# A change to a kernel

A Trainium2 kernel in raw Bass. Each change is traced through the code before it is run; then its result is given, and at the end why.

## The inputs

From the reference program:

~~~python
D_MODEL = 2048
BATCH = 1
SEQ = 256
DEPTH = 1
DEC_BATCH = 8
DEC_SEQ = 16
PAST_LEN = 256
CHUNK = 64
SWA_WIDTH = D_MODEL // 2
GLA_WIDTH = D_MODEL - SWA_WIDTH
SWA_HEAD_DIM = 64
SWA_HEADS = SWA_WIDTH // SWA_HEAD_DIM
SWA_KV_HEADS = max(1, SWA_HEADS // 8)
SWA_GROUP = SWA_HEADS // SWA_KV_HEADS
WINDOW = 128
WINDOW_CHUNKS = WINDOW // CHUNK
BAND = (WINDOW_CHUNKS + 1) * CHUNK
GLA_HEADS = 4
GLA_DV = GLA_WIDTH // GLA_HEADS
GLA_DK = GLA_DV // 2
GLA_GATE_RANK = 16
GLA_GATE_NORM = 16.0
GLA_BLOCK = 16
N_GROUPS = 4
EXPERTS_PER_GROUP = 8
N_EXPERTS = N_GROUPS * EXPERTS_PER_GROUP
TOP_K = 2
EXPERT_HIDDEN = D_MODEL // 4
MOE_BLOCK = 128
N_MOD = 6
EPS = 1e-6
NEG_INF = -1e30
IN_SIZES = (SWA_HEADS * SWA_HEAD_DIM, SWA_KV_HEADS * SWA_HEAD_DIM, SWA_KV_HEADS * SWA_HEAD_DIM,
            GLA_HEADS * GLA_DK, GLA_HEADS * GLA_DK, GLA_HEADS * GLA_DV, GLA_HEADS * GLA_DV,
            GLA_GATE_RANK)
D_IN = sum(IN_SIZES)
~~~

The reference program's inputs, by name, type and shape:

~~~text
x_prompt: float32 [1, 256, 2048]
x_sample: float32 [8, 16, 2048]
cache_swa_k: float32 [1, 8, 128, 2, 64]
cache_swa_v: float32 [1, 8, 128, 2, 64]
state_gla: float32 [1, 8, 4, 128, 256]
c_prompt: float32 [1, 2048]
c_sample: float32 [8, 2048]
g_mix_norm: float32 [1, 2048]
g_ffn_norm: float32 [1, 2048]
w_ada: float32 [1, 2048, 12288]
b_ada: float32 [1, 12288]
w_in: float32 [1, 2048, 4368]
attn_sinks: float32 [1, 16]
w_gla_gate: float32 [1, 16, 512]
b_gla_gate: float32 [1, 512]
g_gla_norm: float32 [1, 256]
w_out: float32 [1, 2048, 2048]
w_router_group: float32 [1, 2048, 4]
b_router_group: float32 [1, 4]
w_router_expert: float32 [1, 2048, 32]
b_router_expert: float32 [1, 32]
w_expert_gate: float32 [1, 32, 2048, 512]
w_expert_up: float32 [1, 32, 2048, 512]
w_expert_down: float32 [1, 32, 512, 2048]
g_final: float32 [2048]
~~~

## The kernel

This version passes the check below. Parts that the changes do not touch are left out, as marked.

~~~python
from contextlib import ExitStack
import concourse.bass as bass
from concourse import mybir
from concourse.alu_op_type import AluOpType as ALU
ACT = mybir.ActivationFunctionType
AX = mybir.AxisListType
F32 = mybir.dt.float32
I32 = mybir.dt.int32
U32 = mybir.dt.uint32
P = 128
D = 2048
KC = D // P
NT = 3
TOK = NT * P
NMOD = 6
# ... lines 16 to 19 left out
NE, GRP, EPG = 32, 4, 8
# ... lines 21 to 23 left out
QN = 512
# ... lines 25 to 28 left out
PRE = 8
RING = 12
# ... lines 31 to 33 left out
U_OUT = U_V + 16
U_MOE = U_OUT + 16
UE = 12
def wait_count(eng, sem, n):
    if not isinstance(n, int) or n > 0:
        eng.wait_ge(sem, n)
def peeled(eng, body, times, chain=None, per=0):
# ... lines 41 to 52 stand in the diff
    def __call__(self, ins):
        ins.then_inc(self.sem, 1)
        self.n += 1
        self.eng.wait_ge(self.sem, self.extra + self.n)
# ... lines 57 to 59 left out
    def wait(self):
        self.eng.wait_ge(self.sem, self.extra + self.n)
    def loop_from_one(self, per):
        self.n -= per
    def enter(self, i, per):
        self.at, self.per, self.extra = self.n, per, i * per
    def leave(self, times):
        assert self.n - self.at == self.per, (self.n - self.at, self.per)
        self.n, self.extra = self.at + times * self.per, 0
def encoder_step(nc, A, O):
    with ExitStack() as ctx:
        def sb(name, shape, dt=F32):
            return ctx.enter_context(nc.sbuf_tensor(name, shape, dt))
        def sem(name):
            return ctx.enter_context(nc.semaphore(name))
        ring = sb("ring", [P, RING * D])
        xbuf = sb("xbuf", [P, NT * D])
        hbuf = sb("hbuf", [P, KC * TOK])
        zbuf = sb("zbuf", [P, 16 * TOK])
        dbuf = sb("dbuf", [P, 2 * D])
        kva = sb("kva", [P, NT, 256])
        modr = sb("modr", [P, NMOD, QN])
# ... lines 82 to 87 left out
        ident = sb("ident", [P, P])
        tri_lt = sb("tri_lt", [P, P])
        ones = sb("ones", [P, P])
# ... lines 91 to 94 left out
        token = sb("token", [P, NT, 1])
        pair = sb("pair", [P, NT, 2])
        half = sb("half", [P, 1])
        half_off = sb("half_off", [P, 1])
        stat = sb("stat", [P, 64])
        rs = sb("rs", [P, 3, 4])
# ... lines 101 to 106 stand in the diff
        ov_f = hbuf[0:1, 4096:5120]
        ov_i = sb("ov_i", [1, 64], I32)
        cur = sb("cur", [P, 8, 1], I32)
        gcur, scur, ocur_i = cur[:, 0:2, :], cur[:, 2:4, :], cur[:, 4, :]
        ocur = stat[:, 56:60].unsqueeze(2)
        bank = [ctx.enter_context(nc.psum_tensor(f"bank{i}", [P, QN], F32)) for i in range(8)]
        h2_dram = nc.dram_tensor("h2_rows", (2 * TOK, D // 2), F32, kind="Internal").ap()
        y_dram = nc.dram_tensor("y_rows", (4 * TOK, D // 2), F32, kind="Internal").ap()
        mod_dram = nc.dram_tensor("mod_rows", (4, 9, D), F32, kind="Internal").ap()
        slots_dram = nc.dram_tensor("slot_table", (NE * TOK + P, 1), I32, kind="Internal").ap()
# ... lines 117 to 135 left out
        after = arena[:, 6272:6400]
# ... lines 137 to 148 left out
        PT = dbuf[:, 3072:4096].rearrange("p (u n) -> p u n", u=2)
# ... lines 150 to 169 left out
        kflat = kva[:, :, :].rearrange("p t c -> p (t c)")
        wr = kflat[:, 0:576].rearrange("p (k c) -> p k c", k=KC)
        br = kflat[:, 576:612]
        gbc = dbuf[:, :].rearrange("p (q c) -> p q c", q=2)
# ... lines 174 to 180 left out
        mods_free = modr[:, 0:3, :].rearrange("p m c -> p (m c)")
        rank_hot = mods_free[:, 0:384].rearrange("p (t q s) -> p t q s", t=NT, q=2)
        pick_val = mods_free[:, 512:896].rearrange("p (t q a e) -> p t q a e", t=NT, q=2, a=2)
        x1_parts = stat[:, 8:20].rearrange("p (t b) -> p t b", t=NT)
        xg = [zbuf[:, 1024 * u:1024 * u + 1024] for u in range(2)]
        xeT = [zbuf[:, 2048 + 1024 * u:3072 + 1024 * u].rearrange("p (c q s) -> p c q s", c=8, q=2)
               for u in range(2)]
        ysb = [zbuf[:, 4096 + 1024 * u:5120 + 1024 * u] for u in range(2)]
        sg = [hbuf[:, 256 * u:256 * u + 256] for u in range(2)]
        hid = [hbuf[:, 512 + 256 * u:768 + 256 * u] for u in range(2)]
# ... lines 191 to 199 stand in the diff
        pick_sb, mod_t = sem("pick_sb"), sem("mod_t")
        brow_in, brow_ps, bcol_sb, part_sb, ab_sb = (sem(n) for n in ("brow_in", "brow_ps", "bcol_sb", "part_sb", "ab_sb"))
        ident_ready, gate_zero, consts = sem("ident_ready"), sem("gate_zero"), sem("consts")
# ... lines 203 to 211 left out
        lg_ps, lg_ln, lg_sb = sem("lg_ps"), sem("lg_ln"), sem("lg_sb")
        cum_ps, cum_exp, qk_sb, a_ps, a_sb = sem("cum_ps"), sem("cum_exp"), sem("qk_sb"), sem("a_ps"), sem("a_sb")
        suf_ps, suf_exp, kk_sb, go_ps, gla_consts = sem("suf_ps"), sem("suf_exp"), sem("kk_sb"), sem("go_ps"), sem("gla_consts")
# ... lines 215 to 238 stand in the diff
        ch_v, ch_a, ch_p, ch_r = sem("ch_v"), sem("ch_a"), sem("ch_p"), sem("ch_r")
        w_ada, w_in, w_out = A["w_ada"][0], A["w_in"][0], A["w_out"][0]
        ada_v = w_ada.rearrange("(k p) (m c) -> p k m c", p=P, m=NMOD)
        in_v = w_in.rearrange("(k p) c -> p k c", p=P)
        out_v = w_out.rearrange("(k p) c -> p k c", p=P)
        eg_v = A["w_expert_gate"][0].rearrange("e (g p c) f -> p e g (c f)", g=2, c=8)
# ... lines 245 to 248 left out
        yout = [O["y_prompt"][0, 0:P, :], O["y_prompt"][0, P:2 * P, :],
                O["y_sample"].rearrange("b t d -> (b t) d")]
        y_rows = y_dram.rearrange("(k t p g) c -> t p k (g c)", k=2, t=NT, g=2)
        h2_rows = h2_dram.rearrange("(t p g) c -> t p (g c)", t=NT, g=2)
        ORDER = (2, 0, 1)
# ... lines 254 to 259 stand in the diff
        def slot_step(hf):
            for s in range(26):
                if 2 + 38 * s // 26 == hf:
# ... lines 263 to 272 left out
        block = ctx.enter_context(nc.Block())
        @block.sync
        def _(sp):
            sp.dma_start(crow[0:1, :], A["c_prompt"]).then_inc(c_in, 16)
            sp.dma_start(crow[1:9, :], A["c_sample"]).then_inc(c_in, 16)
            for t in range(2):
                sp.dma_start(x[:, t, :], A["x_prompt"][0, t * P:(t + 1) * P, :]).then_inc(x_in[t], 16)
            sp.dma_start(x[:, 2, :], A["x_sample"].rearrange("b t d -> (b t) d")).then_inc(x_in[2], 16)
            sp.dma_start(brow[0:32, :], A["b_ada"][0, 0:2 * D].rearrange("(k c) -> k c", c=P)).then_inc(brow_in, 16)
            sp.dma_start(brow[32:48, :], A["g_mix_norm"][0].rearrange("(k c) -> k c", c=P)).then_inc(brow_in, 16)
# ... lines 283 to 315 left out
            for i in range(28):
                n = U_T + i
                c = (QN, COL_QB, COL_QB + QN, COL_VB + 2 * QN, COL_VB + 3 * QN, COL_VB, COL_VB + QN)[i // 4]
                fetch_w(n, in_v[:, 4 * (i % 4):4 * (i % 4) + 4, c:c + QN], quad(w_slot(n)))
                for a in range(ada_by(i), ada_by(i + 1)):
                    fetch_row(a)
            for i in range(16):
                n, c = U_OUT + i, QN * (i // 4)
# ... lines 324 to 334 stand in the diff
                    if first:
                        if j < 4:
                            last = max(n for n in range(U_MOE) if w_slot(n) in (j, j + 1))
                            sp.wait_ge(unit_used, last + 1)
                        elif j == PRE:
                            sp.wait_ge(h2_v, 12)
                            sp.wait_ge(h2_out[1], 16)
                        else:
                            sp.wait_ge(h2T_ps, 8)
                            sp.wait_ge(h2_out[0], 16)
                    else:
                        sp.wait_ge(unit_used, U_MOE + UE * (e - 1) + j + 2)
                    half_v = (eg_v, eu_v, ed_v)[j // 4][:, bass.ds(e, 1), j % 4 // 2, :]
                    sp.dma_start(unit_pair(j), half_v.rearrange("p e f -> p (e f)")).then_inc(loaded[j], 16)
            for j in (4, 6):
                sp.wait_ge(kv_ps, 12)
                sp.wait_ge(sp_out, 16)
                sp.wait_ge(s_st[1], 64)
                sp.dma_start(unit_pair(j), eu_v[:, 0, j // 2 - 2, :]).then_inc(loaded[j], 16)
# ... lines 354 to 370 stand in the diff
            g = nc.gpsimd
            link(g.memset(ident[:, :], 0.0))
            link(g.affine_select(out=ident[:, :], in_=ident[:, :], compare_op=ALU.not_equal, fill=1.0, base=0,
                                 pattern=[[-1, P]], channel_multiplier=1))
            link(g.memset(stat[:, :], 0.0))
            g.memset(stat[:, 45:46], EPS).then_inc(ident_ready, 1)
# ... lines 377 to 474 left out
            g.affine_select(out=after, in_=after, compare_op=ALU.is_gt, fill=0.0, base=0,
                            pattern=[[-1, P]], channel_multiplier=1).then_inc(gla_consts, 1)
            pool.wait_ge(mods, 5)
            for q in range(4):
                g.dma_start(mod_dram[:, :, QN * q:QN * q + QN].rearrange("m r c -> r m c"),
                            modr[32 * q:32 * q + 9, 2:6, :]).then_inc(mod_out, 16)
# ... lines 481 to 486 left out
            g.dma_start(wr[:, :, 0:GRP], A["w_router_group"][0].rearrange("(k p) c -> p k c", p=P)).then_inc(router_in, 16)
            g.dma_start(wr[:, :, GRP:], A["w_router_expert"][0].rearrange("(k p) c -> p k c", p=P)).then_inc(router_in, 16)
            g.dma_start(br[:, 0:GRP], A["b_router_group"].broadcast_to([P, GRP])).then_inc(router_in, 16)
            g.dma_start(br[:, GRP:], A["b_router_expert"].broadcast_to([P, NE])).then_inc(router_in, 16)
            def spread_rows(prompt, sample, m, signal):
                row = mod_dram[m]
                if len(prompt.shape) == 3:
                    row = row.rearrange("r (b c) -> r b c", b=4)
                g.dma_start(prompt, row[0:1].broadcast_to([P] + list(prompt.shape[1:]))).then_inc(signal, 16)
# ... lines 496 to 501 stand in the diff
            g.dma_start(O["gla_state_prompt"][0, 0].rearrange("h k v -> k h v"),
                        state.rearrange("p (h v) -> p h v", h=GH)).then_inc(sp_out, 16)
            for u in range(2):
                pool.wait_ge(s_new, 4 * u + 8)
# ... lines 506 to 509 left out
            pool.wait_ge(s_new, 12)
            spread_rows(*gain_rows, 2, norm_in)
            spread_rows(*shift_rows, 1, norm_in)
            for i, t in enumerate(ORDER):
                pool.wait_ge(h2_v, 4 * i + 4)
                g.dma_start(h2_rows[t], h2[t]).then_inc(h2_out[t], 16)
            pool.wait_ge(unit_used, U_MOE)
# ... lines 517 to 525 left out
            def gather(idx, u):
                settle(0)
                g.indirect_dma_start(xg[u], None, h2_dram, bass.IndirectOffsetOnAxis(idx.bitcast(U32), 0),
                                     bounds_check=rows_max, oob_is_err=False).then_inc(gat[u], 16)
            def scatter(idx, u):
                settle(1)
                g.indirect_dma_start(y_dram, bass.IndirectOffsetOnAxis(idx.bitcast(U32), 0), ysb[u], None,
                                     bounds_check=pairs_max, oob_is_err=False).then_inc(sct[u], 16)
            def column(out, tab, c):
                link(g.tensor_copy(out, tab[:, bass.ds(c, 1)]))
# ... lines 536 to 552 stand in the diff
                    pool.wait_ge(y_v, 2 * i + (u + 1))
                    pool.wait_ge(y_a, 2 * i + (u + 1))
                    column(scur[:, u, :], stab, 2 * i + u)
# ... lines 556 to 591 stand in the diff
        def _(pe):
            mm, tr = nc.tensor.matmul, nc.tensor.transpose
# ... lines 594 to 600 left out
            tr(bank[6][:, 128:176], brow, ident[0:48, 0:48]).then_inc(brow_ps, 1)
# ... lines 602 to 609 left out
            def landed_w(n):
                pe.wait_ge(loaded[w_slot(n)], landing["w", n])
                return unit(w_slot(n))
            def landed_a(n):
                pe.wait_ge(loaded[a_slot(n)], landing["a", n])
# ... lines 615 to 1043 left out
            pe.wait_ge(x1, 5)
# ... lines 1045 to 1057 left out
            pe.wait_ge(x1, 6)
# ... lines 1059 to 1061 left out
            pe.wait_ge(hot_sb, 1)
            table(2)
            pe.wait_ge(hot_sb, 2)
            table(0)
# ... lines 1066 to 1072 stand in the diff
                for c in range(8):
                    last = tr(bank[c // 4][:, (c % 4) * P:(c % 4 + 1) * P], rows[:, c, :], ident[:, :])
                last.then_inc(eT_ps, 1)
            def expert_landed(j, e):
                j -= j % 2
                pe.wait_ge(loaded[j], 16 * loads[j] + 16 + e * 16)
            def up(u, e, t_need):
                pe.wait_ge(eT_v, t_need)
                pe.wait_ge(eT_a, t_need)
                for j in range(8):
                    expert_landed(j, e)
                    w = unit(j).rearrange("p (k f) -> p k f", k=4)
                    for kk_ in range(4):
                        k = 4 * (j % 4) + kk_
                        for q in range(2):
                            last = mm(bank[2 + u][64 * q:64 * q + 64, 256 * (j // 4):256 * (j // 4) + 256],
                                      xeT[u][:, k % 8, k // 8, :], w[:, kk_, 256 * q:256 * q + 256],
                                      start=(k == 0), stop=(k == KC - 1))
                    last.then_inc(unit_used, 1)
            def hidden_T(u, e):
                pe.wait_ge(hid_sb, e + 1)
                units = hid[u].rearrange("p (n c) -> p c n", c=2)
                for c in range(2):
                    last = tr(bank[4][:, c * P:(c + 1) * P], units[:, c, :], ident[:, :])
                last.then_inc(hT_ps, 1)
            def down(u, e):
                pe.wait_ge(hT_sb, e + 1)
                if isinstance(e, int) and e == 0:
                    pe.wait_ge(ov_rdy, 1)
                wait_count(pe, y_v, e)
                wait_count(pe, y_a, e)
                for k in range(4):
                    expert_landed(8 + k, e)
                    for n in range(2):
                        for q in range(2):
                            last = mm(bank[5 + n][64 * q:64 * q + 64, :], hidT[u][:, k % 2, k // 2, :],
# ... lines 1109 to 1121 stand in the diff
            n_over = pe.value_load(ov_i[0:1, 0:1], min_val=0, max_val=NOVER)
# ... lines 1123 to 1134 stand in the diff
            af = nc.scalar.activation
            cp = nc.scalar.copy
            def inv_rms(sq, n_done, cols, out, n, root=rs):
                act.wait_ge(sq, n_done)
                af(root[:, 0, out], stat[:, cols], ACT.Ln, scale=1.0 / n, bias=stat[:, 45:46]).then_inc(rlog, 1)
                rcount[0] += 1
                act.wait_ge(rlog, rcount[0])
                af(root[:, 0, out], root[:, 0, out], ACT.Exp, scale=-0.5).then_inc(rstd, 1)
# ... lines 1143 to 1145 left out
            af(ctmp.rearrange("p k r -> p (k r)"), bank[5][:, 0:9 * KC], ACT.Exp, scale=-1.0).then_inc(c_exp, 1)
            for t in range(NT):
                act.wait_ge(x_in[t], 16)
# ... lines 1149 to 1152 left out
                af(hbuf[:, 0:D], x[:, t, :], ACT.Square, accum_out=stat[:, t:t + 1]).then_inc(xsq, 1)
# ... lines 1154 to 1189 left out
            def probs_copy(r):
# ... lines 1191 to 1193 left out
                src, dst = bank[6], PT[:, r % 2, :]
# ... lines 1195 to 1202 left out
            def values_copy(r):
                act.wait_ge(o_ps, r + 1)
                src = bank[4][:, 384:512]
# ... lines 1206 to 1261 left out
            def head_norms(t, p):
                n = 3 * p + t
                act.wait_ge(go_ps, n + 1)
                for hh in range(2):
                    last = af(ogsq[:, hh * DV:(hh + 1) * DV], bank[O_BANK[t]][:, hh * DV:(hh + 1) * DV], ACT.Square,
                              accum_out=hsum[:, 2 * n + hh:2 * n + hh + 1])
# ... lines 1268 to 1334 left out
            for n, G in enumerate(GROUPS):
                act.wait_ge(g_arg, n + 1)
                af(rt[:, G, 128:134], rt[:, G, 128:134], ACT.Exp).then_inc(g_exp, 1)
            def rows_copy(u, n):
                act.wait_ge(eT_ps, n + 1)
                cp(xeT[u][:, 4:8, :, :].rearrange("p c q s -> p (c q s)"), bank[1][:, :]).then_inc(eT_a, 1)
            def exp_gate(u, e):
                act.wait_ge(gu_ps_need(e)[0], gu_ps_need(e)[1])
                af(sg[u], bank[2 + u][:, 0:256], ACT.Exp, scale=-1.0).then_inc(gu_exp, 1)
# ... lines 1344 to 1392 stand in the diff
            v = nc.vector
            ts, tt, stt, cp = v.tensor_scalar, v.tensor_tensor, v.scalar_tensor_tensor, v.tensor_copy
# ... lines 1395 to 1423 left out
            for g in range(4):
                for m in range(2):
# ... lines 1426 to 1428 left out
                    src = bank[6][:, 36 * m:36 * m + 36].rearrange("p (c r) -> p c r", r=9)
# ... lines 1430 to 1656 left out
            gated_norm(1, 1)
            gated_norm(2, 1)
# ... lines 1659 to 1665 stand in the diff
                return tt(xs, xs, mul_tmp[:, t, :], ALU.add)
            for b in range(3):
                dve.wait_ge(unit_used, U_OUT + 4 * b + 4)
                if b:
                    dve.wait_ge(x1, b)
                for t in range(NT):
                    last = residual(t, b)
                last.then_inc(x1, 1)
            def normed_rows(i):
                t = ORDER[i]
                if i < 2:
                    dve.wait_ge(out_ps, i + 1)
                else:
                    dve.wait_ge(unit_used, U_MOE)
                dve.wait_ge(x1, 3 + i)
                residual(t, 3).then_inc(x1, 1)
                dve.wait_ge(x1sq, 10 + i)
                v.tensor_reduce(stat[:, t:t + 1], x1_parts[:, t, :], AX.X, ALU.add).then_inc(x1sum, 1)
# ... lines 1684 to 1759 left out
            cp(stat[:, 44:45], stat[:, 0:1]).then_inc(tabs, 1)
            link(stt(rt[:, :, 142:144], rt[:, :, 88:90], float(TOK), rt[:, :, 140:142], ALU.mult, ALU.add))
            link(cp(dest_i[:, :].rearrange("p (q t) -> p t q", q=2), rt[:, :, 142:144]))
            cp(stat[:, 43:44], stat[:, 0:1]).then_inc(dest_rdy, 1)
            def rows_copy(u, n):
                dve.wait_ge(eT_ps, n + 1)
                cp(xeT[u][:, 0:4, :, :].rearrange("p c q s -> p (c q s)"), bank[0][:, :]).then_inc(eT_v, 1)
            def hidden(u, e):
                dve.wait_ge(gu_exp, e + 1)
# ... lines 1769 to 1771 left out
                tt(hid[u], sg[u], bank[2 + u][:, 256:512], ALU.mult).then_inc(hid_sb, 1)
            def y_copy(u, e, sct_need):
                dve.wait_ge(unit_used, U_MOE + UE + e * UE)
                wait_count(dve, sct[u], sct_need)
                cp(ysb[u][:, 0:QN], bank[5][:, :]).then_inc(y_v, 1)
            rows_copy(0, 0)
            dve.wait_ge(g_exp, 2)
            group_sum, pair_sum, second = rt[:, :, 136], rt[:, :, 137], rt[:, :, 132]
            link(v.tensor_reduce(group_sum, rt[:, :, 128:132], AX.X, ALU.add))
            link(ts(pair_sum, second, 1.0, None, ALU.add))
# ... lines 1782 to 1788 stand in the diff
            for w in range(1, TOK // W):
                link(stt(ex, cnt, float(w * W), ex, ALU.is_gt, ALU.add))
# ... lines 1791 to 1803 left out
            link(v.tensor_reduce(res[:, 1 + NOVER:1 + 2 * NOVER], le, AX.X, ALU.add))
            o = res[:, 1 + NOVER:1 + 2 * NOVER]
            link(tt(o, iota_e[0:1, 0:NOVER], o, ALU.subtract))
            link(ts(o, o, 1.0, float(W), ALU.add, ALU.mult))
            link(stt(o, res[:, 1:1 + NOVER], float(TOK), o, ALU.mult, ALU.add))
# ... lines 1809 to 1859 stand in the diff
        "w_expert_down", "g_final"]
_OUTS = [("y_prompt", (1, 256, 2048)), ("y_sample", (8, 16, 2048)), ("swa_k_prompt", (1, 1, 128, 2, 64)),
# ... lines 1862 to 1880 left out
~~~

## The check

Each version is built for the chip and then run in the instruction-level simulator with its race detector on. The run must end, and the outputs must be finite and agree with the reference within bounds. A version can fail by a data race, a semaphore race, a deadlock, NaN or inf, wrong values, a read of memory that it has not written, or a refusal by the build. The simulator fills memory that was never written with NaN and refuses most reads of bytes that still belong to an earlier tile. The race detector takes semaphore waits and drains, with what follows from them, as order. Queue order serves between TensorE's matmuls and transposes, except in the row-tile case below; on another engine it does not order a compute instruction's write after an earlier compute instruction's read, whatever the distance. It also counts as data races, when nothing orders them, two engines on one PSUM bank and 32-partition quadrant, reads included; two matmuls from different row tiles of one tiling mode into one bank and quadrant; and two Pool instructions in which different Q7 cores both read or both write the same 16 partitions, the cores being counted from each operand's start partition. A wait on an engine's compute instruction covers its earlier compute instructions. Most reads of SBUF or PSUM bytes last written under another tensor's name are refused, padding included.

## Change 1, to the kernel above

~~~diff
--- before.py
+++ after.py
@@ -41,12 +41,13 @@
     body(0)
     if chain:
         chain.loop_from_one(per)
-    with eng.Fori(1, times) as i:
+    with eng.Fori(1, times - 1) as i:
         if chain:
             chain.enter(i, per)
         body(i)
         if chain:
-            chain.leave(times)
+            chain.leave(times - 1)
+    body(times - 1)
 class Chain:
     def __init__(self, eng, sem):
         self.eng, self.sem, self.n, self.extra, self.at = eng, sem, 0, 0, 0
@@ -101,6 +102,7 @@
         rt = low[:, 0:NT * 256].rearrange("p (t c) -> p t c", t=NT)
         gtab = sb("gtab", [P, NE + 1])
         stab = sb("stab", [P, NE])
+        slot_pair = sb("slot_pair", [P, 1])
         dest_i = sb("dest_i", [P, 2 * NT], I32)
         tok_i = sb("tok_i", [P, 2 * NT], I32)
         gate = sb("gate", [P, 2, NT])
@@ -191,9 +193,18 @@
         hidT = [hbuf[:, 1024 + 256 * u:1280 + 256 * u].rearrange("p (c q s) -> p c q s", c=2, q=2)
                 for u in range(2)]
         gfin = hbuf[:, 2048:4096]
+        gate_half = hbuf[:, 5120:6144]
+        iota_p = mods_free[:, 0:2 * TOK]
+        hot = mods_free[:, 2 * TOK + 128:3 * TOK + 128]
+        mods_late = modr[:, 3:6, :].rearrange("p m c -> p (m c)")
+        diag = mods_late[:, 0:768].rearrange("p (q t n) -> p q t n", q=2, t=NT)
+        gate_row = mods_late[:, 768:1536]
+        zero = modr[:, 5, :]
+        hot2 = kflat
+        y_prompt = zbuf[:, 4096:5120]
         yk = [ring[:, 4096 * t:4096 * t + 4096].rearrange("p (k d) -> p k d", k=2) for t in range(NT)]
         sqf = ring[:, 12288:14336]
-        loaded = [sem(f"loaded{s}") for s in range(RING)]
+        loaded = [sem(f"loaded{s}") if s < PRE or s % 2 == 0 else None for s in range(RING)]
         unit_used, ada_used = sem("unit_used"), sem("ada_used")
         x_in = [sem("x_in0"), sem("x_in1"), sem("x_in_s")]
         c_in, small_in, cache_in, bias_in = (sem(n) for n in ("c_in", "small_in", "cache_in", "bias_in"))
@@ -215,24 +226,26 @@
         silu_sb, qs_sb, past_ps, past_sb = sem("silu_sb"), sem("qs_sb"), sem("past_ps"), sem("past_sb")
         s_in = [sem("s_in0"), sem("s_in1")]
         s_st = [sem("s_st0"), sem("s_st1")]
-        kv_ps, s_new, inter, sp_out = sem("kv_ps"), sem("s_new"), sem("inter"), sem("sp_out")
+        kv_ps, s_new, sp_out = sem("kv_ps"), sem("s_new"), sem("sp_out")
         osq, r_exp, og_sb, ogT_ps, ogT_sb = sem("osq"), sem("r_exp"), sem("og_sb"), sem("ogT_ps"), sem("ogT_sb")
         mod_out, gate_in, norm_in, gbc_in, ffn_in = (sem(n) for n in ("mod_out", "gate_in", "norm_in", "gbc_in", "ffn_in"))
-        x_in2, x1, x1sq, x1sum = sem("x_in2"), sem("x1"), sem("x1sq"), sem("x1sum")
-        out_ps, h2_v, hot_sb, table_ps, count_ps = sem("out_ps"), sem("h2_v"), sem("hot_sb"), sem("table_ps"), sem("count_ps")
+        x1, x1sq, x1sum = sem("x1"), sem("x1sq"), sem("x1sum")
+        out_ps, h2_v, hot_sb, table_ps = sem("out_ps"), sem("h2_v"), sem("hot_sb"), sem("table_ps")
         h2_out = [sem("h2_out0"), sem("h2_out1"), sem("h2_out2")]
         h2T_ps, h2T_sb, logit_ps = sem("h2T_ps"), sem("h2T_sb"), sem("logit_ps")
         g_arg, g_exp, rank_rdy, rank_ps, dest_rdy = sem("g_arg"), sem("g_exp"), sem("rank_rdy"), sem("rank_ps"), sem("dest_rdy")
         slots_init, slots_set, tabs = sem("slots_init"), sem("slots_set"), sem("tabs")
-        ov_rdy, xg_zero, gfin_in = sem("ov_rdy"), sem("xg_zero"), sem("gfin_in")
+        ov_rdy, gfin_in = sem("ov_rdy"), sem("gfin_in")
         gat = [sem("gat0"), sem("gat1")]
         sct = [sem("sct0"), sem("sct1")]
         eT_ps, eT_v, eT_a = sem("eT_ps"), sem("eT_v"), sem("eT_a")
-        gu_ps, gu_exp, hid_sb, hT_ps, hT_sb = sem("gu_ps"), sem("gu_exp"), sem("hid_sb"), sem("hT_ps"), sem("hT_sb")
-        y_v, y_a, moe_done, y_gated = sem("y_v"), sem("y_a"), sem("moe_done"), sem("y_gated")
+        gu_exp, hid_sb, hT_ps, hT_sb = sem("gu_exp"), sem("hid_sb"), sem("hT_ps"), sem("hT_sb")
+        y_v, y_a, y_gated = sem("y_v"), sem("y_a"), sem("y_gated")
+        y_zero, gates_sb, diag_sb, rows_ps, hot_rdy, iota_rdy = (sem(n) for n in ("y_zero", "gates_sb", "diag_sb", "rows_ps", "hot_rdy", "iota_rdy"))
+        early, block_rdy, last_rdy, y2_rdy = sem("early"), sem("block_rdy"), sem("last_rdy"), sem("y2_rdy")
+        over_ps, over_x, late_ps = sem("over_ps"), sem("over_x"), sem("late_ps")
         yk_in = [sem("yk_in0"), sem("yk_in1"), sem("yk_in2")]
-        fin_rs, fin_mul = sem("fin_rs"), sem("fin_mul")
-        fin_sum, fin_sq, fin_rdy, fin_out = sem("fin_sum"), sem("fin_sq"), sem("fin_rdy"), sem("fin_out")
+        fin_sum, fin_rdy, fin_out = sem("fin_sum"), sem("fin_rdy"), sem("fin_out")
         rlog, rstd = sem("rlog"), sem("rstd")
         ocur_rdy = sem("ocur_rdy")
         ocur_in, router_in = sem("ocur_in"), sem("router_in")
@@ -254,6 +267,7 @@
         TR_BANKS = (6, 7, 0, 1)
         GROUPS = (slice(2, 3), slice(0, 2))
         LOGITS = {2: (2, 0), 0: (5, 0), 1: (5, 64)}
+        LATE_BANKS = ((0, 1, 2, 3), (4, 7, 5, 6), (0, 1, 2, 3))
         RANKS = {2: (3, 0), 0: (4, 0), 1: (4, 32)}
         O_BANK, ST_BANK, M_BANK = (3, 4, 7), (5, 6), (5, 6, 5)
         STEPS = [(t, 4 * half + m) for half in range(2) for t in range(2) for m in range(4)]
@@ -324,11 +338,11 @@
                 if i == 4:
                     sp.wait_ge(ogT_ps, 6)
                     sp.wait_ge(og_sb, 6)
-                    sp.dma_start(x[:, 0, :], A["x_prompt"][0, 0:P, :]).then_inc(x_in2, 16)
-                    sp.dma_start(x[:, 2, :], A["x_sample"].rearrange("b t d -> (b t) d")).then_inc(x_in2, 16)
+                    sp.dma_start(x[:, 0, :], A["x_prompt"][0, 0:P, :]).then_inc(x_in[0], 16)
+                    sp.dma_start(x[:, 2, :], A["x_sample"].rearrange("b t d -> (b t) d")).then_inc(x_in[2], 16)
                 if i == 8:
                     sp.wait_ge(kv_ps, 12)
-                    sp.dma_start(x[:, 1, :], A["x_prompt"][0, P:2 * P, :]).then_inc(x_in2, 16)
+                    sp.dma_start(x[:, 1, :], A["x_prompt"][0, P:2 * P, :]).then_inc(x_in[1], 16)
                 fetch_w(n, out_v[:, 4 * (i % 4):4 * (i % 4) + 4, c:c + QN], quad(w_slot(n)))
             def expert(e, first):
                 for j in (0, 2, 8, 10) if first else range(0, UE, 2):
@@ -354,17 +368,37 @@
             expert(0, True)
             with sp.Fori(1, NE) as e:
                 expert(e, False)
+            def rows_back(t):
+                sp.dma_start(yk[t], y_rows[t]).then_inc(yk_in[t], 16)
+            for t in range(NT):
+                sp.wait_ge(unit_used, U_MOE + UE * (NE - 1) + 2 * t + 2)
+                if t == 0:
+                    sp.wait_ge(sct[0], 16 * 16)
+                    sp.wait_ge(sct[1], 16 * 15)
+                rows_back(t)
             sp.wait_ge(ov_rdy, 1)
             n_over = sp.value_load(ov_i[0:1, 0:1], min_val=0, max_val=NOVER)
+            sp.wait_ge(yk_in[2], 16)
             with sp.If(n_over > 0):
+                sp.wait_ge(early, 2)
                 with sp.Fori(0, n_over) as i:
                     e = sp.value_load(ov_i[0:1, bass.ds(i + 1, 1)], min_val=0, max_val=NE - 1)
                     for j in range(0, UE, 2):
                         sp.wait_ge(unit_used, U_MOE + UE * (NE - 1) + UE * i + j + 2)
                         half_v = (eg_v, eu_v, ed_v)[j // 4][:, bass.ds(e, 1), j % 4 // 2, :]
                         sp.dma_start(unit_pair(j), half_v.rearrange("p e f -> p (e f)")).then_inc(loaded[j], 16)
+                sp.wait_ge(last_rdy, 1)
+                rows_back(2)
+                sp.wait_ge(yk_in[2], 32)
             with sp.Else():
                 sp.nop()
+            sp.nop().then_inc(y2_rdy, 1)
+            for t in range(NT):
+                for hh in range(2):
+                    c = slice(1024 * hh, 1024 * hh + 1024)
+                    sp.wait_ge(fin_rdy, 2 * t + hh + 1)
+                    sp.dma_start(yout[t][:, c], x[:, t, c]).then_inc(fin_out, 16)
+            sp.wait_ge(fin_out, 32 * NT)
         @block.gpsimd
         def _(pool):
             link = Chain(pool, ch_p)
@@ -496,6 +530,9 @@
                 for b in range(DEC_B):
                     g.dma_start(sample[DEC_T * b:DEC_T * b + DEC_T], row[b + 1:b + 2].broadcast_to([DEC_T] + list(sample.shape[1:]))).then_inc(signal, 16)
             pool.wait_ge(mod_out, 64)
+            link(g.memset(zero, 0.0))
+            g.dma_start(y_dram.rearrange("(p n) (b c) -> p (n b) c", p=P, c=QN),
+                        zero.unsqueeze(1).broadcast_to([P, 8 * NT, QN])).then_inc(y_zero, 16)
             pool.wait_ge(unit_used, U_OUT)
             spread_rows(gsb[:, :, 0, :], gsb[:, :, 1, :], 0, gate_in)
             pool.wait_ge(s_new, 4)
@@ -536,17 +573,20 @@
             column(gcur[:, 0, :], gtab, 0)
             gather(gcur[:, 0, :], 0)
             pool.wait_ge(logit_ps, NT)
+            g.iota(iota_p, [[1, 2 * TOK]], base=0, channel_multiplier=0,
+                   allow_small_or_imprecise_dtypes=True).then_inc(iota_rdy, 1)
             spread_rows(gbc[:, 0, :], gbc[:, 1, :], 3, gbc_in)
+            for q in range(2):
+                g.dma_start(gate_half[64 * q:64 * q + 64, :],
+                            mod_dram[3, 0:1, 1024 * q:1024 * q + 1024].broadcast_to([64, 1024])).then_inc(gbc_in, 16)
             pool.wait_ge(x1, 6)
             g.dma_start(gfin, A["g_final"].unsqueeze(0).broadcast_to([P, D])).then_inc(gfin_in, 16)
-            pool.wait_ge(slots_init, 16)
-            pool.wait_ge(dest_rdy, 1)
-            for c in range(2 * NT):
-                g.indirect_dma_start(slots_dram, bass.IndirectOffsetOnAxis(dest_i[:, c:c + 1].bitcast(U32), 0),
-                                     tok_i[:, c:c + 1], None).then_inc(slots_set, 16)
+            pool.wait_ge(y_zero, 16)
             pool.wait_ge(tabs, 2)
             def expert_rows(i):
                 for u in range(2):
+                    if isinstance(i, int) and 2 * i + u == NE - 1:
+                        return
                     wait_count(pool, eT_ps, 2 * i + u)
                     column(gcur[:, 1 - u, :], gtab, 2 * i + (u + 1))
                     gather(gcur[:, 1 - u, :], 1 - u)
@@ -556,36 +596,30 @@
                     scatter(scur[:, u, :], u)
             peeled(pool, expert_rows, NE // 2, link, 8)
             link.wait()
-            pool.wait_ge(gat[0], 16 * 17)
+            pool.wait_ge(gat[1], 16 * 16)
+            pool.wait_ge(sct[0], 16 * 16)
+            pool.wait_ge(sct[1], 16 * 15)
+            pool.wait_ge(slots_init, 16)
+            pool.wait_ge(dest_rdy, 1)
             pool.wait_ge(ov_rdy, 1)
-            pool.wait_ge(sct[0], 16 * 16)
-            pool.wait_ge(sct[1], 16 * 16)
-            pool.wait_ge(slots_set, 16 * 2 * NT)
             n_over = pool.value_load(ov_i[0:1, 0:1], min_val=0, max_val=NOVER)
             with pool.If(n_over > 0):
+                for c in range(2 * NT):
+                    g.indirect_dma_start(slots_dram, bass.IndirectOffsetOnAxis(dest_i[:, c:c + 1].bitcast(U32), 0),
+                                         tok_i[:, c:c + 1], None).then_inc(slots_set, 16)
+                pool.wait_ge(slots_set, 16 * 2 * NT)
                 with pool.Fori(0, n_over) as i:
-                    link.enter(i, 2)
+                    link.enter(i, 1)
                     at = pool.value_load(ov_i[0:1, bass.ds(i + 1 + NOVER, 1)], min_val=0, max_val=NE * TOK)
+                    pool.wait_ge(block_rdy, i + 1)
                     for q in range(2):
                         g.dma_start(cur[64 * q:64 * q + 64, 4, :], slots_dram[bass.ds(at, W), :]).then_inc(ocur_in, 16)
                     pool.wait_ge(ocur_rdy, i + 1)
                     gather(gcur[:, 0, :], 0)
-                    pool.wait_ge(y_v, NE + 1 + i)
-                    pool.wait_ge(y_a, NE + 1 + i)
-                    scatter(scur[:, 0, :], 0)
                     link.wait()
-                    pool.wait_ge(sct[0], 16 * 17 + 16 * i)
-                    pool.wait_ge(gat[0], 16 * 18 + 16 * i)
+                    pool.wait_ge(gat[0], 16 * 17 + 16 * i)
             with pool.Else():
                 pool.nop()
-            pool.nop().then_inc(moe_done, 1)
-            for t in range(NT):
-                pool.wait_ge(fin_rdy, t + 1)
-                if t < 2:
-                    g.tensor_tensor(x[:, t, :], x[:, t, :], gfin, ALU.mult).then_inc(fin_mul, 1)
-                    pool.wait_ge(fin_mul, t + 1)
-                g.dma_start(yout[t], x[:, t, :]).then_inc(fin_out, 16)
-            pool.wait_ge(fin_out, 16 * NT)
             pool.wait_ge(sp_out, 16)
             pool.wait_ge(kv_out, 64)
         @block.tensor
@@ -1066,7 +1100,7 @@
             table(1).then_inc(table_ps, 1)
             for j in range(NT):
                 last = mm(bank[6][:, 0:NE], ones[:, :], rt[:, ORDER[j], 96:128], start=(j == 0), stop=(j == NT - 1))
-            last.then_inc(count_ps, 1)
+            last.then_inc(table_ps, 1)
             def rows_T(u, e, gat_need):
                 pe.wait_ge(gat[u], gat_need)
                 rows = xg[u].rearrange("p (n c) -> p c n", c=8)
@@ -1109,13 +1143,32 @@
                                       unit(8 + k)[:, 1024 * q + QN * n:1024 * q + QN * n + QN],
                                       start=(k == 0), stop=(k == 3))
                     last.then_inc(unit_used, 1)
+            def gate_rows():
+                pe.wait_ge(diag_sb, 1)
+                for q, b in ((0, 3), (1, 7)):
+                    for t in range(NT):
+                        last = mm(bank[b][:, 128 + t * P:256 + t * P], ones[:, :], diag[:, q, t, :], start=True, stop=True)
+                    last.then_inc(rows_ps, 1)
+            def back_to_tokens(t, n, b, more):
+                r = slice(64 * (n // 2), 64 * (n // 2) + 64)
+                src = ysb[1] if t == 2 else y_prompt
+                if more:
+                    for k in range(2):
+                        mm(bank[b][:, :], diag[:, k, t, :], yk[t][:, k, QN * n:QN * n + QN], start=(k == 0), stop=False)
+                return mm(bank[b][:, :], hot[r, t * P:t * P + P], src[r, QN * (n % 2):QN * (n % 2) + QN],
+                          start=not more, stop=True)
             rows_T(0, 0, 16)
             def two_experts(i):
                 for u in range(2):
                     e = 2 * i + u
+                    if isinstance(i, int) and e == 1:
+                        pe.wait_ge(gates_sb, 1)
                     up(u, e, e + 1)
-                    rows_T(1 - u, e + 1, 16 * i + 16 * (1 + u))
+                    if not (isinstance(i, int) and e == NE - 1):
+                        rows_T(1 - u, e + 1, 16 * i + 16 * (1 + u))
                     hidden_T(u, e)
+                    if isinstance(i, int) and e == 0:
+                        gate_rows()
                     down(u, e)
             peeled(pe, two_experts, NE // 2)
             pe.wait_ge(ov_rdy, 1)
@@ -1123,12 +1176,26 @@
             with pe.If(n_over > 0):
                 with pe.Fori(0, n_over) as i:
                     e = i + NE
-                    rows_T(0, e + 1, 16 * 18 + 16 * i)
-                    up(0, e, e + 2)
+                    pe.wait_ge(block_rdy, i + 1)
+                    pe.wait_ge(hot_rdy, i + 1)
+                    for t in range(NT):
+                        for n in range(4):
+                            wait_count(pe, over_x, 12 * i + 4 * t + n)
+                            back_to_tokens(t, n, 7, False).then_inc(over_ps, 1)
+                    rows_T(0, e, 16 * 17 + 16 * i)
+                    up(0, e, e + 1)
                     hidden_T(0, e)
                     down(0, e)
             with pe.Else():
                 pe.nop()
+            pe.wait_ge(last_rdy, 1)
+            for t in range(NT):
+                if t == 2:
+                    pe.wait_ge(y2_rdy, 1)
+                for n in range(4):
+                    if t == 2:
+                        pe.wait_ge(fin_sum, n + 1)
+                    back_to_tokens(t, n, LATE_BANKS[t][n], t == 2).then_inc(late_ps, 1)
         @block.scalar
         def _(act):
             link = Chain(act, ch_a)
@@ -1344,49 +1411,68 @@
             def gu_ps_need(e):
                 return unit_used, U_MOE + 8 + e * UE
             def y_copy(u, e, sct_need):
-                act.wait_ge(hT_ps, e + 1)
-                cp(hidT[u].rearrange("p c q s -> p (c q s)"), bank[4][:, 0:256]).then_inc(hT_sb, 1)
                 act.wait_ge(unit_used, U_MOE + UE + e * UE)
                 wait_count(act, sct[u], sct_need)
                 cp(ysb[u][:, QN:2 * QN], bank[6][:, :]).then_inc(y_a, 1)
             for t in range(NT):
                 act.wait_ge(h2_out[t], 16)
             rows_copy(0, 0)
+            def gated(t):
+                act.wait_ge(yk_in[t], 16)
+                af(yk[t][:, 0, :], yk[t][:, 0, :], ACT.Copy, scale=gate[:, 0, t:t + 1]).then_inc(y_gated, 1)
+            def last_rows(e):
+                act.wait_ge(unit_used, U_MOE + UE + e * UE)
+                for n in range(2):
+                    last = cp(ysb[1][:, QN * n:QN * n + QN], bank[5 + n][:, :])
+                last.then_inc(y_a, 1)
+            def hidden_copy(u, e):
+                act.wait_ge(hT_ps, e + 1)
+                cp(hidT[u].rearrange("p c q s -> p (c q s)"), bank[4][:, 0:256]).then_inc(hT_sb, 1)
             def two_experts(i):
                 for u in range(2):
                     e = 2 * i + u
                     exp_gate(u, e)
-                    rows_copy(1 - u, e + 1)
-                    y_copy(u, e, 16 * i)
+                    if isinstance(i, int) and e == 0:
+                        rows_copy(1 - u, e + 1)
+                        hidden_copy(u, e)
+                        act.wait_ge(y_zero, 16)
+                        for q, b in ((0, 3), (1, 7)):
+                            act.wait_ge(rows_ps, q + 1)
+                            last = cp(gate_row[:, TOK * q:TOK * q + TOK], bank[b][:, 128:512])
+                        last.then_inc(gates_sb, 1)
+                        y_copy(u, e, 0)
+                    elif isinstance(i, int) and e == NE - 1:
+                        hidden_copy(u, e)
+                        gated(0)
+                        act.wait_ge(sct[1], 16 * 15)
+                        last_rows(e)
+                        gated(1)
+                    else:
+                        rows_copy(1 - u, e + 1)
+                        hidden_copy(u, e)
+                        y_copy(u, e, 16 * i)
             peeled(act, two_experts, NE // 2)
             act.wait_ge(ov_rdy, 1)
             n_over = act.value_load(ov_i[0:1, 0:1], min_val=0, max_val=NOVER)
             with act.If(n_over > 0):
                 with act.Fori(0, n_over) as i:
-                    rows_copy(0, i + NE + 1)
+                    rows_copy(0, i + NE)
                     exp_gate(0, i + NE)
-                    y_copy(0, i + NE, 16 * 16 + 16 * i)
+                    hidden_copy(0, i + NE)
+                    last_rows(i + NE)
             with act.Else():
                 act.nop()
-            act.wait_ge(moe_done, 1)
-            for t in range(NT):
-                nc.scalar.dma_start(yk[t], y_rows[t]).then_inc(yk_in[t], 16)
-            def gated(t):
-                act.wait_ge(yk_in[t], 16)
-                af(yk[t][:, 0, :], yk[t][:, 0, :], ACT.Copy, scale=gate[:, 0, t:t + 1]).then_inc(y_gated, 1)
-            gated(0)
-            gated(1)
-            for t in range(NT):
-                act.wait_ge(fin_sum, t + 1)
-                if t:
-                    act.wait_ge(fin_sq, t)
-                af(sqf, x[:, t, :], ACT.Square, accum_out=stat[:, t:t + 1]).then_inc(fin_sq, 1)
-                inv_rms(fin_sq, t + 1, slice(t, t + 1), slice(t, t + 1), D)
-                if t == 0:
-                    gated(2)
-                if t < 2:
-                    act.wait_ge(fin_rs, t + 1)
-                    af(x[:, t, :], x[:, t, :], ACT.Copy, scale=rs[:, 0, t:t + 1]).then_inc(fin_rdy, 1)
+            def late_squares(t):
+                for n in range(4):
+                    act.wait_ge(fin_sum, 4 * t + n + 1)
+                    act.wait_ge(x1sq, 12 + 4 * t + n)
+                    af(sqf[:, 0:QN], x[:, t, QN * n:QN * n + QN], ACT.Square, accum_out=x1_parts[:, t, n:n + 1]).then_inc(x1sq, 1)
+            late_squares(0)
+            late_squares(1)
+            inv_rms(x1sum, 4, slice(0, 1), slice(0, 1), D)
+            inv_rms(x1sum, 5, slice(1, 2), slice(1, 2), D)
+            late_squares(2)
+            inv_rms(x1sum, 6, slice(2, 3), slice(2, 3), D)
         @block.vector
         def _(dve):
             link = Chain(dve, ch_v)
@@ -1659,7 +1745,8 @@
             for n in range(8):
                 sample_states(n)
             dve.wait_ge(gate_in, 144)
-            dve.wait_ge(x_in2, 48)
+            for t in range(NT):
+                dve.wait_ge(x_in[t], 32)
             def residual(t, b):
                 xs = x[:, t, QN * b:QN * b + QN]
                 link(tt(mul_tmp[:, t, :], bank[3 * (b % 2) + t][:, :], gsb[:, b, t // 2, :], ALU.mult))
@@ -1782,7 +1869,9 @@
             link(tt(group_sum, group_sum, pair_sum, ALU.mult))
             link(v.reciprocal(gate[:, 0, :], group_sum))
             link(tt(gate[:, 1, :], gate[:, 0, :], second, ALU.mult))
-            dve.wait_ge(count_ps, 1)
+            d = ident[:, :].unsqueeze(1).unsqueeze(1).broadcast_to([P, 2, NT, P])
+            tt(diag, d, gate[:, :, :].unsqueeze(3).broadcast_to([P, 2, NT, P]), ALU.mult).then_inc(diag_sb, 1)
+            dve.wait_ge(table_ps, 2)
             cnt = bank[6][0:1, 0:NE]
             ex, cum, tmp = ov_f[:, 0:32], ov_f[:, 32:64], ov_f[:, 64:96]
             link(v.memset(ex, 0.0))
@@ -1809,51 +1898,114 @@
             link(cp(res[:, 0:1], cum[:, 31:32]))
             link(cp(ov_i[:, 0:1 + 2 * NOVER], res[:, 0:1 + 2 * NOVER]))
             cp(ov_i[:, 60:61], ov_i[:, 0:1]).then_inc(ov_rdy, 1)
+            def slot_gates():
+                link(stt(hot2, iota_p, slot_pair[:, 0:1], gate_row, ALU.is_equal, ALU.mult))
+                tt(hot, hot2[:, 0:TOK], hot2[:, TOK:2 * TOK], ALU.add).then_inc(hot_rdy, 1)
+            def last_rows(e):
+                dve.wait_ge(unit_used, U_MOE + UE + e * UE)
+                tt(y_prompt[:, 0:QN], bank[5][:, :], gate_half[:, 0:QN], ALU.mult)
+                tt(y_prompt[:, QN:2 * QN], bank[6][:, :], gate_half[:, QN:2 * QN], ALU.mult).then_inc(y_v, 1)
+            def early_sum(t):
+                y0, y1 = yk[t][:, 0, :], yk[t][:, 1, :]
+                dve.wait_ge(y_gated, t + 1)
+                link(stt(y0, y1, gate[:, 1, t:t + 1], y0, ALU.mult, ALU.add))
+            def early_add(t):
+                y0 = yk[t][:, 0, :]
+                link(tt(y0, y0, gbc[:, 0, :], ALU.mult))
+                tt(x[:, t, :], x[:, t, :], y0, ALU.add).then_inc(early, 1)
+            late_tmp = [xg[1][:, 0:QN], xg[1][:, QN:2 * QN], zbuf[:, 3072:3584], zbuf[:, 3584:4096]]
+            def add_rows(t, n, b, chain):
+                xs = x[:, t, QN * n:QN * n + QN]
+                if t < 2:
+                    return tt(xs, xs, bank[b][:, :], ALU.add)
+                chain(tt(late_tmp[n], bank[b][:, :], gbc[:, 1, QN * n:QN * n + QN], ALU.mult))
+                return tt(xs, xs, late_tmp[n], ALU.add)
             def two_experts(i):
                 for u in range(2):
                     e = 2 * i + u
                     hidden(u, e)
-                    rows_copy(1 - u, e + 1)
-                    y_copy(u, e, 16 * i)
+                    if isinstance(i, int) and e == 0:
+                        rows_copy(1 - u, e + 1)
+                        y_copy(u, e, 0)
+                        dve.wait_ge(iota_rdy, 1)
+                        dve.wait_ge(gates_sb, 1)
+                        link(ts(slot_pair[:, :], stab[:, NE - 1:NE], half[:, 0:1], 0.5, ALU.subtract, ALU.mult))
+                        slot_gates()
+                    elif isinstance(i, int) and e == NE - 1:
+                        dve.wait_ge(gbc_in, 176)
+                        early_sum(0)
+                        early_add(0)
+                        dve.wait_ge(sct[0], 16 * 16)
+                        last_rows(e)
+                    else:
+                        rows_copy(1 - u, e + 1)
+                        y_copy(u, e, 16 * i)
             peeled(dve, two_experts, NE // 2, link, 6)
             dve.wait_ge(ov_rdy, 1)
             n_over = dve.value_load(ov_i[0:1, 0:1], min_val=0, max_val=NOVER)
+            dve.wait_ge(hot_rdy, 1)
+            dve.wait_ge(y_v, NE)
+            dve.wait_ge(y_a, NE)
+            links = link.n
             with dve.If(n_over > 0):
+                early_sum(1)
+                early_add(1)
+                dve.wait_ge(early, 2)
                 with dve.Fori(0, n_over) as i:
-                    link.enter(i, 8)
+                    link.enter(i, 13)
+                    cp(stat[:, 43:44], stat[:, 0:1]).then_inc(block_rdy, 1)
+                    for t in range(NT):
+                        for n in range(4):
+                            dve.wait_ge(over_ps, 12 * i + 4 * t + n + 1)
+                            add_rows(t, n, 7, link).then_inc(over_x, 1)
+                    dve.wait_ge(over_x, 12 * i + 12)
                     dve.wait_ge(ocur_in, 32 * i + 32)
                     a0, m0 = ocur[:, 0, :], ocur[:, 1, :]
                     link(cp(a0, ocur_i))
+                    link(cp(slot_pair[:, :], a0[:, :]))
                     link(ts(m0, a0, float(TOK), -float(TOK), ALU.is_ge, ALU.mult))
                     link(tt(m0, m0, a0, ALU.add))
                     link(ts(m0, m0, 2.0, half[:, 0:1], ALU.mult, ALU.add))
-                    link(ts(a0, a0, 2.0, half[:, 0:1], ALU.mult, ALU.add))
-                    cp(gcur[:, 0, :], m0)
-                    cp(scur[:, 0, :], a0).then_inc(ocur_rdy, 1)
-                    rows_copy(0, i + NE + 1)
+                    cp(gcur[:, 0, :], m0).then_inc(ocur_rdy, 1)
+                    slot_gates()
+                    rows_copy(0, i + NE)
                     hidden(0, i + NE)
-                    y_copy(0, i + NE, 16 * 16 + 16 * i)
+                    last_rows(i + NE)
+                    dve.wait_ge(hot_rdy, i + 2)
+                    dve.wait_ge(y_v, i + NE + 1)
+                    dve.wait_ge(y_a, i + NE + 1)
+                cp(stat[:, 43:44], stat[:, 0:1]).then_inc(last_rdy, 1)
             with dve.Else():
-                dve.nop()
+                link.n, link.extra = links, 0
+                cp(stat[:, 43:44], stat[:, 0:1]).then_inc(last_rdy, 1)
+                early_sum(1)
+                early_add(1)
             fin = Chain(dve, ev_v)
             fin.n = 8
             dve.wait_ge(gfin_in, 16)
-            dve.wait_ge(gbc_in, 144)
+            def add_late(t):
+                if t < 2:
+                    dve.wait_ge(early, t + 1)
+                for n in range(4):
+                    dve.wait_ge(late_ps, 4 * t + n + 1)
+                    add_rows(t, n, LATE_BANKS[t][n], fin).then_inc(fin_sum, 1)
+            def squares_sum(t):
+                dve.wait_ge(x1sq, 16 + 4 * t)
+                v.tensor_reduce(stat[:, t:t + 1], x1_parts[:, t, :], AX.X, ALU.add).then_inc(x1sum, 1)
             def normed(t):
                 refine(t + 11, slice(t, t + 1), slice(t, t + 1), D)
-                if t < 2:
-                    dve.nop().then_inc(fin_rs, 1)
-                    return
-                stt(x[:, t, :], x[:, t, :], rs[:, 0, t:t + 1], gfin, ALU.mult, ALU.mult).then_inc(fin_rdy, 1)
-            for t in range(NT):
-                y0, y1 = yk[t][:, 0, :], yk[t][:, 1, :]
-                dve.wait_ge(y_gated, t + 1)
-                fin(stt(y0, y1, gate[:, 1, t:t + 1], y0, ALU.mult, ALU.add))
-                fin(tt(y0, y0, gbc[:, t // 2, :], ALU.mult))
-                tt(x[:, t, :], x[:, t, :], y0, ALU.add).then_inc(fin_sum, 1)
-                if t:
-                    normed(t - 1)
-            normed(NT - 1)
+                for hh in range(2):
+                    c = slice(1024 * hh, 1024 * hh + 1024)
+                    stt(x[:, t, c], x[:, t, c], rs[:, 0, t:t + 1], gfin[:, c], ALU.mult, ALU.mult).then_inc(fin_rdy, 1)
+            add_late(0)
+            add_late(1)
+            squares_sum(0)
+            squares_sum(1)
+            normed(0)
+            normed(1)
+            add_late(2)
+            squares_sum(2)
+            normed(2)
 _INS = ["x_prompt", "x_sample", "cache_swa_k", "cache_swa_v", "state_gla", "c_prompt", "c_sample", "g_mix_norm",
         "g_ffn_norm", "w_ada", "b_ada", "w_in", "attn_sinks", "w_gla_gate", "b_gla_gate", "g_gla_norm", "w_out",
         "w_router_group", "b_router_group", "w_router_expert", "b_router_expert", "w_expert_gate", "w_expert_up",
~~~

### Trace

1. The hunks, in order.
 - `peeled` runs trips 1 to times-2 in a loop, then `body(times - 1)` unrolled.
 - New buffer `slot_pair`. New views `gate_half` (hbuf 5120:6144), `iota_p`, `hot`, `diag`, `gate_row`, `zero` (modr), `hot2` (kva) and `y_prompt` (the bytes of `ysb[0]`). `loaded` holds None at 9 and 11.
 - Semaphores are dropped and added; `LATE_BANKS` is new.
 - SP: `x_in2` becomes `x_in[t]`; `rows_back`, `y2_rdy` and the output DMAs move here.
 - Pool: zero fill of y_dram, iota, `gate_half` loads; no gather or scatter after expert 31; overflow without scatter; output multiply removed.
 - PE: `gate_rows` (banks 3, 7), `back_to_tokens`.
 - ACT: `hidden_copy`, `last_rows` (banks 5, 6), `gated`, `late_squares`.
 - DVE: `diag`, `slot_gates`, `last_rows` (banks 5, 6), early and late sums.

2. Do the chains still count? With DVE per=6, `body(0)` adds 3+2+3=8 links; `loop_from_one(6)` leaves n0+2. Trip i adds 6i, so trip 1 starts at n0+8 and trip 14 ends at n0+92. `leave(15)` gives n0+2+90=n0+92. The unrolled trip 15 continues from there. In the DVE overflow, four `add_rows` links for t=2, five for the indices, one in `slot_gates` and three in `hidden` (per=6 over two experts) make 13. Else resets `link.n = links`. The Pool overflow drops one settle, 2 to 1. Counts hold.

3. Gathers and scatters. The first gather is gat[0]=16. Trips 0 to 14 add one on each side, trip 15 adds only gat[1] and sct[0], as `2 * i + u == NE - 1` returns. So gat[0]=256, gat[1]=256, sct[0]=256, sct[1]=240. The waits `16 * 16`, `16 * 15` and the overflow's `16 * 17 + 16 * i` match. `rows_T` in trip 15, u=0, needs gat[1] 16*15+16=256, which arrives.

4. Do `zero` and `diag` overwrite live modr? `zero` is modr[:, 5], mods_late 1024:1536, filled after `mod_out` 64, hence after the DMA read it. `diag` takes 0:768 and does not meet it. `gate_row` (768:1536) does, but ACT has `act.wait_ge(y_zero, 16)` before writing it. DVE reached `diag` through `gate_in` 144, issued after `mod_out` 64. Closed.

5. Is `iota_p` (mods_free 0:768) written while `rank_hot` and `pick_val` are still needed? Pool issues it after `column(gcur[:, 0, :], gtab, 0)`, which needs gtab, made from the tables PE computes from them. The wait in front of that column is among left-out lines; as the column already needs gtab, the printed text shows no fault.

6. `gate_half` is loaded after `logit_ps` 3, so the hbuf rows it covers are finished with. `gbc_in` totals 9*16+32=176, the value DVE waits for. `y_prompt` is written after `sct[0]` 256, so scatter 30 has read it. ACT rewrites `ysb[1]` after `sct[1]` 240, expert 29's scatter. These close.

7. `rows_back(t)`: yk[t] is ring units 2t and 2t+1; the wait U_MOE+372+2t+2 is the use of exactly those units by expert 31. For t=0 both sct totals are awaited, so y_dram is complete apart from expert 31 and overflow rows, which are zero from the fill; Pool waits `y_zero` before any scatter.

8. Deadlock at expert 0? PE: `up`, `rows_T(1)`, `hidden_T`, `gate_rows` (diag_sb, set by DVE before its expert loop), `down`. ACT copies bank 3 and bank 7 after `rows_ps`, then raises `gates_sb`; PE waits for it only at expert 1 before `up(1)` reuses bank 3. No cycle. In overflow, SP waits `early` 2, DVE needs `y_gated` 2, and ACT gives that after its `last_rows`, independent of SP's later loads. No cycle.

9. Expert 31 on banks 5 and 6. `down(1, 31)` brings unit_used to U_MOE+12+372. ACT runs `hidden_copy(u, e)`, `gated(0)`, `act.wait_ge(sct[1], 16 * 15)`, then `last_rows`: `act.wait_ge(unit_used, U_MOE + UE + e * UE)` and `cp(ysb[1][:, QN * n:QN * n + QN], bank[5 + n][:, :])` for n=0, 1. DVE runs `early_sum(0)`, `early_add(0)`, `dve.wait_ge(sct[0], 16 * 16)`, then its own `last_rows` with the same unit_used value, reading `bank[5][:, :]` and then `bank[6][:, :]`.

10. Does any wait order those two pairs of reads? From ACT to DVE: DVE waits `y_gated` 1, which `gated(0)` raises, but that instruction precedes ACT's `last_rows` and does not cover it. The later `y_gated` 2 is awaited in `early_sum(1)`, and `y_a` NE after the expert loop, both past DVE's reads. The sct[0] wait covers expert 30's scatter, which needed y_a only to 31, while ACT's last read raises y_a to 32. From DVE to ACT: ACT waits neither `y_v` nor `early` before its copies. `hT_ps` and `sct[1]` precede. Both are released only by PE's last matmul.

11. So ACT and DVE may read bank 5 together, on all four quadrants, and likewise bank 6. The Trainium skill's PSUM page says two engines on one bank and quadrant collide, reads against reads included, with no arbitration. The old version gave DVE bank 5 and ACT bank 6 in `y_copy`, so no pair shared a bank. DVE's early sums may delay it in time, but that is not an order by semaphore. The overflow loop repeats the pair: `hidden`, `rows_copy` and `last_rows` on each side, with y_v and y_a awaited only at the trip's end.

12. Remaining places. `back_to_tokens` has K=64 and M=128, rows 0 or 64. In the overflow, bank 7 changes row tile between n=1 and n=2 only after `over_x`. In the late part each n has its own bank, and t=2 reuses bank n with the same row half after `fin_sum` n+1. The K=128 diag matmuls and the K=64 one share a bank at t=2 but are of different tiling modes, which overlap in rows. DVE's `y_prompt` products have one PSUM input each, which is legal. Semaphores 9 and 11 of `loaded` are missing; expert paths use only even slots, while `w_slot` and `a_slot` are left out.

13. `late_squares` starts at x1sq 12 and the reductions wait 16, 20, 24; `x1sum` goes 4, 5, 6. `normed` follows ACT's squares through these. `fin_out` totals 6*16=96=32*NT. These close.

14. Weighing: counts, slots and values appear consistent. The fault is the unordered reads of banks 5 and 6 by ACT and DVE after expert 31, on the path taken whatever the routing. The forecast is a data race on a PSUM bank; a detector that judged by actual overlap only could let it through.

Verdict before the run: it fails with a data race (chance of passing: 20 in 100).

### Result

The version failed with a data race.

~~~text
PsumBankConflict: PSUM bank conflict (core 0): DVE READ(bank5) and the earlier Activation READ(bank5) both use PSUM bank 5, partitions 0-31, and nothing orders them: the earlier instruction is Activation instruction #413 and engine DVE is only synchronized with Activation instructions through #412.
Prior Instruction I-5149 : ACT TensorCopy wait:S[unit_used]>=437 out=[dt.float32@zbuf_set+5120:[[6144, 128], [1, 512]]] in=[dt.float32@bank5_set:[[512, 128], [1, 512]]] 
Current Instruction I-6539 : DVE TensorTensor wait:S[unit_used]>=437 out=[dt.float32@zbuf_set+4096:[[6144, 128], [1, 512]]] in=[dt.float32@bank5_set:[[512, 128], [1, 512]], dt.float32@hbuf_set+5120:[[6144, 128], [1, 512]]] op=AluOpType.mult 
~~~

## Trying a fix

Steps 9 to 11 found this. I-6539 is DVE's `y_prompt` product and I-5149 ACT's copy into `ysb[1]`; both read bank5 after `unit_used` 437. In DVE's `last_rows`, `y_a` at `e + 1` covers both ACT copies, also in overflow.

~~~diff
--- before.py
+++ after.py
@@ -1904,4 +1904,5 @@
             def last_rows(e):
                 dve.wait_ge(unit_used, U_MOE + UE + e * UE)
+                dve.wait_ge(y_a, e + 1)
                 tt(y_prompt[:, 0:QN], bank[5][:, :], gate_half[:, 0:QN], ALU.mult)
                 tt(y_prompt[:, QN:2 * QN], bank[6][:, :], gate_half[:, QN:2 * QN], ALU.mult).then_inc(y_v, 1)
~~~

`y_a` reaches 31 after expert 30 and 32 after ACT's second copy for expert 31, so the wait orders DVE's reads of banks 5 and 6. Overflow block i gives NE + i + 1, again `e + 1`. ACT waits for nothing from DVE's `last_rows` before those increments, so no cycle appears. The main risk is a later fault in the overflow or final sums that this stop hid. Chance of passing: 70 in 100.

The patched version passed the check.

The pass confirms the cause and the added order: the patch cures the fault, though it was not run on a chip. DVE's bank 5 product now also waits for ACT's bank 6 copy, so the two `last_rows` no longer overlap. Counting each ACT copy separately would keep some of that overlap. The one line serves expert 31 and the overflow blocks; no run tested the overflow use alone. "ACT waits for nothing from DVE's `last_rows`" holds for that trip; in overflow PE's `down` waits `y_v` at `e`, raised by the previous one.

## Why change 1 failed

The Trainium skill's PSUM page gives the deciding rule: two engines on one bank and quadrant collide, ScalarE and VectorE reads included, with wrong data returned. Before the change `y_copy` split the banks between the engines, so no order between their reads was needed. A run on a chip would raise the collision error and could read wrong data whenever the reads overlap in time.

The trace in hindsight. The trace's forecast was right. Step 10 decided it.

Some loose claims are wrong. Step 1's "no gather or scatter after expert 31": expert 31's own scatter is gone too, and the overflow blocks still gather. Step 10's "released only by PE's last matmul": ACT also waits `hT_ps`, `yk_in[0]` and `sct[1]`, DVE `y_gated` and `sct[0]`; that matmul is their common release. Step 11's "awaited only at the trip's end": PE's `down` also waits `y_v` and `y_a` at 32+i, though before that trip's reads, so its finding stands. Its list "on each side" is also loose: `hidden` is DVE's alone, and ACT has `exp_gate` and `hidden_copy` there.

Steps 2, 5, 6 and 12 lean partly on left-out lines (`settle`, `hidden`, the wait before the first column, other `hbuf` users, `w_slot`). The overflow pair of step 11 gets its order from the same line of the patched version; no printed message shows that pair failing.

To carry over. When a change makes two engines each drain both PSUM banks that they used to split, check that their reads of one bank and quadrant are ordered. A wait on one engine's read, or on a later compute instruction or drain of that engine, orders them if it comes before the other's read, directly or through another engine. Here `y_a`, raised by ACT's bank 6 copy, covers its bank 5 copy as well. A shared wait on the producing matmul does not order the two reads.
